# A change to a kernel

A Trainium2 kernel in raw Bass. Each change is traced through the code before it is run; then its result is given, and at the end why.

## The inputs

From the reference program:

~~~python
D_MODEL = 1024
BATCH = 1
SEQ = 128
DEPTH = 2
DEC_BATCH = 1
DEC_SEQ = 512
PAST_LEN = 128
GRID_W = 64
N_BRANCH = 4
BRANCH_W = 512
POOL_WINDOWS = (2, 4, 8, 16)
POOL_GROUP = BRANCH_W // len(POOL_WINDOWS)
NAT_HEADS = 8
NAT_HD = 64
NAT_WIN_R = 8
NAT_WIN_C = 16
NAT_QBLK = 16
NAT_KBLK = 2 * NAT_WIN_C
CONV_W = 31
DIFF_HEADS = 4
DIFF_HD = 64
POOL_IN = BRANCH_W
NAT_IN = 3 * NAT_HEADS * NAT_HD
CONV_IN = 2 * BRANCH_W
DIFF_IN = 2 * (DIFF_HEADS * 2 * DIFF_HD) + DIFF_HEADS * 2 * DIFF_HD
IN_COLS = POOL_IN + NAT_IN + CONV_IN + DIFF_IN
PEER_HEADS = 8
PEER_NKEYS = 128
PEER_N = PEER_NKEYS * PEER_NKEYS
PEER_DK = 256
PEER_TOPK = 16
PEER_CHUNK = 128
QBLOCK = 128
ROPE_BASE = 10000.0
EPS = 1e-6
NEG_INF = -1e30
kernel_name = 'hybrid_diffusion_pool_nat_conv_diff_peer_step'
F32 = jnp.float32
~~~

The reference program's inputs, by name, type and shape:

~~~text
x_prompt: float32 [1, 128, 1024]
x_sample: float32 [1, 512, 1024]
cache_nat_k: float32 [1, 2, 128, 8, 64]
cache_nat_v: float32 [1, 2, 128, 8, 64]
cache_diff_k: float32 [1, 2, 128, 4, 2, 64]
cache_diff_v: float32 [1, 2, 128, 4, 128]
c: float32 [1, 1024]
c_ctx: float32 [1024]
w_ada: float32 [2, 1024, 6144]
b_ada: float32 [2, 6144]
norm1_g: float32 [2, 1024]
norm2_g: float32 [2, 1024]
w_in: float32 [2, 1024, 4608]
pool_w: float32 [2, 4, 128, 128]
pool_scale: float32 [2, 512]
nat_q_g: float32 [2, 64]
nat_k_g: float32 [2, 64]
nat_rel_bias: float32 [2, 8, 15, 31]
conv_w: float32 [2, 31, 512]
conv_b: float32 [2, 512]
conv_ln_g: float32 [2, 512]
conv_ln_b: float32 [2, 512]
diff_q_g: float32 [2, 64]
diff_k_g: float32 [2, 64]
diff_lambda_p: float32 [2, 4, 64]
diff_subln_g: float32 [2, 128]
w_branch: float32 [2, 4, 512, 1024]
w_gate: float32 [2, 1024, 4096]
b_gate: float32 [2, 4096]
w_out: float32 [2, 1024, 1024]
peer_w_query: float32 [2, 1024, 2048]
peer_sub_keys: float32 [2, 8, 2, 128, 128]
peer_u: float32 [2, 16384, 1024]
peer_v: float32 [2, 16384, 1024]
~~~

## The kernel

This version passes the check below. Parts that the changes do not touch are left out, as marked.

~~~python
import itertools
from contextlib import ExitStack
import concourse.bass as bass
import numpy as np
from concourse import mybir
F32 = mybir.dt.float32
U32 = mybir.dt.uint32
ALU = mybir.AluOpType
ACT = mybir.ActivationFunctionType
AX_X = mybir.AxisListType.X
ds = bass.ds
P = 128
D = 1024
KD = D // P
SEQ, LAT, PAST = 128, 512, 128
# ... lines 16 to 19 left out
EPS = 1e-6
NEG_INF = -1e30
GRID_W, ROWS = 64, 8
NJ, QB, KB = 4, 16, 32
WIN_C, WIN_R = 16, 8
COL0 = [min(max(j * QB - WIN_C // 2, 0), GRID_W - KB) for j in range(NJ)]
CONV_W = 31
POOL_WINDOWS = (2, 4, 8, 16)
PAD = 16
BW = 512
HEADS, NKEYS, TOPK = 8, 128, 16
NEXP = NKEYS * NKEYS
LOWEST = -3.0e38
PAIRS = HEADS * TOPK
GH = HEADS // 2
# ... lines 35 to 41 stand in the diff
    if _l + 1 < DEPTH:
        PASSES += [("A", _l + 1, 0, NADA)]
    PASSES += [("B", _l, C_MERGE, NCH), ("C", _l, C_OUT, NCH)]
ORDER = [(_s, _l, _c) for _s, _l, _lo, _hi in PASSES for _c in range(_lo, _hi)]
PLACE = {_k: _q for _q, _k in enumerate(ORDER)}
NPOS = len(ORDER)
def chunk_at(s, l, c):
    if s == "L":
        s = "F" if c < C_MERGE else "B"
    return PLACE[s, l, c]
def stored_at(q):
    s, l, c = ORDER[q]
    return NADA * l + c if s == "A" else NADA * DEPTH + NCH * l + c
S_PSC, S_CW, S_CB, S_LG, S_LB, S_SUB, S_BG = 0, 4, 128, 132, 136, 140, 141
NSMALL = 173
QK = [(b, t) for b in ("dq", "dk", "nq", "nk") for t in range(NL)]
LNM_AT, LNV_AT = 6, 11
JOBS = [("diff", h, t) for h in range(4) for t in range(NL)]
JOBS += [("nat", h, j) for h in range(8) for j in range(NL)]
NJOBS = len(JOBS)
NDIFF = 4 * NL
MAPS = [2 if kind == "diff" else 1 for kind, _, _ in JOBS]
MAP0 = [sum(MAPS[:n]) for n in range(NJOBS)]
# ... lines 65 to 74 stand in the diff
PJOBS = [("diff", h) for h in range(4)] + [("nat", h) for h in range(8)]
PMAPS = [2 if kind == "diff" else 1 for kind, _ in PJOBS]
PMAP0 = [sum(PMAPS[:n]) for n in range(len(PJOBS))]
NPJ, NPM = len(PJOBS), sum(PMAPS)
PJOB_AT = {K_ATT + (2 * j if j < 4 else j + 4): j for j in range(NPJ)}
def row_bank(l, n):
    return 1 + 2 * (n % 2) if l else (1, 6, 7)[n]
def gather_of(k):
    return PAIRS + 24 * k // 10
H_SUMS, H_NORM, H_QUERY, H_HN, HSTEPS = 9, 10, 13, 30, 32
HC = 2 * P
def norm_at(t):
    return 24 + 32 * t
ROUTE_FROM = gather_of(PSTEPS - 1) + 4
def half_of(k):
    return 2 + 36 * k // 10
UNIT, ENDS, TURN = {}, {}, {}
_held, _turns = [0] * 8, {"L": 0, "C": 0, "P": 0, "E": 0}
def unit(s, l, u, bank, c=None):
    UNIT[s, l, u] = (bank, _held[bank])
    _held[bank] += 1
    if c is None:
        TURN[s, l, u] = _turns[s]
        _turns[s] += 1
    else:
        ENDS[s, l, u] = chunk_at(s, l, c)
def with_norm(units):
    out = []
    for n, u in enumerate(units):
        out.append(u)
        out += ["lnm"] * (n == LNM_AT) + ["lnv"] * (n == LNV_AT)
# ... lines 106 to 114 stand in the diff
    names += [(u, ends.get(u)) for u in with_norm([f"{b}{t}" for b, t in QK])]
    names += [(f"pw{g}", None) for g in range(4)] + [(f"dr{h}", None) for h in range(4)]
    names += [(f"o{d}", C_OUT + d) for d in range(KD)] + [("q0", C_QUERY)]
    for n in range(1, 16):
        names += [(f"q{n}", C_QUERY + n), (f"s{n - 1}", None)]
    names += [("s15", None)]
    for n, (u, c) in enumerate(names):
        if u == "o0":
            unit("L", l, "rms2", 6)
        unit("L", l, u, 7 if u == "rms1" and l == 0 else n % 4, c)
def second_units(l):
    names = [(f"o{d}", C_OUT + d) for d in range(KD)] + [("rms2", None), ("q0", C_QUERY)]
    for n in range(1, 16):
        names += [(f"q{n}", C_QUERY + n), (f"s{n - 1}", None)]
    names += [("s15", None)]
    for n, (u, c) in enumerate(names):
# ... lines 131 to 139 stand in the diff
        unit("P", l, u, n % 4, c)
    for k in range(K_ATT, K_MERGE):
        if k in PJOB_AT:
            j = PJOB_AT[k]
            for i in range(PMAPS[j]):
                unit("P", l, f"S{j}.{i}", i if PJOBS[j][0] == "diff" else j % 2)
        if k - 3 in PJOB_AT:
            unit("P", l, f"T{PJOB_AT[k - 3]}", 2)
        if k - 4 in PJOB_AT:
            unit("P", l, f"V{PJOB_AT[k - 4]}", 3)
        if k == K_DR:
            unit("P", l, "dr", 3)
    names = [(f"o{d}", C_OUT + d) for d in range(KD)] + [("rms2", None), ("q0", C_QUERY)]
    for n in range(1, 16):
        names += [(f"q{n}", C_QUERY + n), (f"s{n - 1}", None)]
# ... lines 155 to 208 left out
def backbone(nc, xT, cT, w, ada, small, rowg, lamrow, clay, poolw, subk, rope, edge, mask, bias, ckn, ckd,
             cvn, cvd, experts, y_prompt, y_sample, o_nk, o_nv, o_dk, o_dv):
    with ExitStack() as cx:
# ... lines 212 to 219 left out
        arena = sb("arena", [P, 28800])
# ... lines 221 to 244 left out
        def at(tensor, start, *shape):
            n = int(np.prod(shape))
            v = tensor[:, start:start + n]
            if len(shape) == 1:
                return v
            names = "abcd"[:len(shape)]
            return v.rearrange(f"p ({' '.join(names)}) -> p {' '.join(names)}", **dict(zip(names, shape)))
        PADDED = LAT + 2 * PAD
        yT = at(arena, 0, 16, LAT)
        U = at(arena, 4096, 4, PADDED)
        acc = at(arena, 4096 + 4 * PADDED, 4, LAT)
        csqv = at(arena, 4096, 4, LAT)
        xs = at(arena, 0, NL, KD, P)
        A0, B0 = 8320, 15488
        sq = at(arena, A0, NL, KD, P)
        tsq, txs, trstd = at(arena, 6144, KD, P), at(arena, 7168, KD, P), at(T, 2560, P)
        dqT, dkT, dv = at(arena, A0, 4, LAT), at(arena, A0 + 2048, 4, TOK), at(arena, A0 + 4608, 5, BW)
        nqT, nkT = at(arena, B0, 4, LAT), at(arena, B0 + 2048, 4, TOK)
        vwin, nvc = at(arena, B0 + 4608, 8, BW), at(arena, B0 + 8704, BW)
        vst = at(arena, B0 + 4608, 2, BW)
        rstd = at(T, 0, LAT)
        merged = at(arena, 20608, 2, 4096)[:, :, 0:KD * HC].rearrange("p b (k c) -> p b k c", k=KD)
        gt = at(arena, 12416, 2, LAT)
        prod = at(arena, 13440, 2, LAT)
        droots = at(arena, 14464, 4, LAT)
        sq2, xs2 = at(arena, 4096, KD, HC), at(arena, 6144, 2, KD, P)
        rstd2, qst = at(T, 512, HC), at(T, 768, 2, HC)
        sk = at(arena, 26752, 16, NKEYS)
        scores = at(arena, 0, NL, 16, NKEYS)
        rows = at(arena, A0, NS, 2 * D)
# ... lines 275 to 279 left out
        obuf = at(arena, 24704, 2, D)
# ... lines 281 to 288 left out
        lroute, proute = routing(bsb, 256), routing(arena, 26752)
# ... lines 290 to 292 left out
        psq, pxs = at(arena, 0, KD, P), at(arena, 3072, KD, P)
        pdqT, pdkT, pdv = at(arena, 0, 4, P), at(arena, 512, 4, P), at(arena, 1024, BW)
        pnqT, pnkT, pnv = at(arena, 1536, 4, P), at(arena, 2048, 4, P), at(arena, 2560, BW)
        pmerged = at(arena, 3072, KD, P)
        psq2, pxs2 = at(arena, 0, KD, P), at(arena, 1024, KD, P)
        pscores = at(arena, 24704, 16, NKEYS)
        csil32 = at(arena, 28416, KD, 32)
        mrow = [at(arena, 16512, 2, 512), at(arena, 24704, 2, 512)]
        psk = at(arena, 4096, 16, NKEYS)
        pyT = at(arena, 24704, 16, P)
        pU, pacc, pcsq = at(arena, 26752, 4, PP), at(arena, 27392, 4, P), at(arena, 26752, 4, P)
        pwork = [at(arena, 27904 + i * PP, PP) for i in range(3)]
        pgt, pprod = at(arena, 27904, 2, P), at(arena, 28160, 2, P)
        prstd = at(T, 512, P)
        psg, ppt, pqst = at(T, 640, 2, P), at(T, 640, 2, P), at(T, 640, 2, P)
        prs = at(T, 896, P)
        pqsq, pqn = at(T, 1024, 512), at(T, 1536, 2, 512)
        pprob = at(T, 1024, 2, 2, P)
        pdsq, pdroots = at(T, 1536, 512), at(T, 2048, 512)
# ... lines 312 to 318 stand in the diff
        w_done = [sem(f"w_done{i}") for i in range(RING)]
        free = [sem(f"bank_free{i}") for i in range(8)]
        turn = {s: sem(f"unit_{s}") for s in "LCPE"}
        const_in, ctab, pool_own, x_in = sem("const_in"), sem("ctab"), sem("pool_own"), sem("x_in")
        csil_zero, csil_ok, ada_ok = sem("csil_zero"), sem("csil_ok"), sem("ada_ok")
        ada_row, ada_rows, ada_cols = sem("ada_row"), sem("ada_rows"), sem("ada_cols")
        dve_own, act_own = sem("dve_own"), sem("act_own")
        p_x, p_param, p_lam, p_sq, p_root, p_h = [sem(n) for n in ("p_x", "p_param", "p_lam", "p_sq", "p_root", "p_h")]
        p_lamsum, p_lamexp, p_uzero, p_conv, p_diff = [sem(n) for n in ("p_lamsum", "p_lamexp", "p_uzero", "p_conv", "p_diff")]
        p_qsq, p_qms, p_qroot, p_qfin, p_qevac, p_state = [sem(n) for n in ("p_qsq", "p_qms", "p_qroot", "p_qfin", "p_qevac", "p_state")]
        p_cen, p_csq, p_croot, p_cnorm, p_yconv = [sem(n) for n in ("p_cen", "p_csq", "p_croot", "p_cnorm", "p_yconv")]
        p_max, p_exp, p_prob, p_pt, p_out = [sem(n) for n in ("p_max", "p_exp", "p_prob", "p_pt", "p_out")]
        p_dsq, p_droot, p_ydiff = sem("p_dsq"), sem("p_droot"), sem("p_ydiff")
        p_half, p_gate, p_br, p_merged, p_subk = [sem(n) for n in ("p_half", "p_gate", "p_br", "p_merged", "p_subk")]
        p_idx, p_top, p_gexp, p_gok = sem("p_idx"), sem("p_top"), sem("p_gexp"), sem("p_gok")
# ... lines 334 to 341 left out
        vb_out, vb_in = [sem(f"vb_out{i}") for i in range(2)], sem("vb_in")
# ... lines 343 to 353 left out
        def bank(key, cols=512):
            return ps[:, UNIT[key][0], 0:cols]
# ... lines 356 to 358 left out
        def free_of(key):
            return free[UNIT[key][0]]
# ... lines 361 to 374 left out
        def wait_unit(eng, key):
            if key in ENDS:
                eng.wait_ge(w_done[ENDS[key] % RING], ENDS[key] // RING + 1)
            else:
                eng.wait_ge(turn[key[0]], TURN[key] + 1)
        def row_of(i):
            return prow0[i % 3] if i < EARLY else prow[i % NP]
# ... lines 382 to 410 left out
        def _(gp):
# ... lines 412 to 451 left out
            def prompt_mixer(l):
# ... lines 453 to 461 left out
                yield K_RMS1
                gp.memset(pU, 0.0).then_inc(p_uzero, 1)
                yield K_RMS1
                own.link(gp.memset(at(arena, 27904, 3 * PP), 0.0))
                for g, win in enumerate(POOL_WINDOWS):
                    yield K_POOL + g
                    wait_freed(gp, ("P", l, f"pl{g}"))
                    pause(gp)
                    own.link(gp.tensor_copy(pwork[0][:, PAD:PAD + SEQ], pyT[:, g, :]))
                    yield K_POOL + g
                    for means in pool_means(*pwork, SEQ, g, win):
                        yield K_POOL + g
# ... lines 474 to 486 left out
            for l in range(DEPTH):
                gp.wait_ge(h_ready, 24 * l + KD)
                if l == 0:
                    wait_unit(gp, ("P", 0, "s15"))
                pause(gp)
                gp.memset(U, 0.0).then_inc(u_zero, 1)
                own.link(gp.memset(at(bsb, 0, 3, PADDED), 0.0))
                gp.dma_start(dkT[:, :, LAT:TOK], ckd[l]).then_inc(ctx_in, 16)
                gp.dma_start(nkT[:, :, LAT:TOK], ckn[l]).then_inc(ctx_in, 16)
                gp.dma_start(dv[:, NL, :], cvd[l]).then_inc(ctx_in, 16)
                gp.dma_start(nvc, cvn[l]).then_inc(ctx_in, 16)
                work = [at(bsb, i * PADDED, PADDED) for i in range(3)]
                for g, win in enumerate(POOL_WINDOWS):
                    wait_freed(gp, ("L", l, f"pl{g}"))
                    pause(gp)
                    own.link(gp.tensor_copy(work[0][:, PAD:PAD + LAT], yT[:, g, :]))
                    for means in pool_means(*work, LAT, g, win):
# ... lines 504 to 513 stand in the diff
                    gp.indirect_dma_start(row_of(i), None, experts,
                                          bass.IndirectOffsetOnAxis(ap=peidx[:, i:i + 1], axis=0)).then_inc(p_row0[i % 3], 16)
                gp.wait_ge(p_acc, l * PAIRS + EARLY)
                pause(gp)
                vg = vscr.rearrange("(r c) n -> r c n", c=GRID_W)
                for j in range(NJ):
                    for half in range(2):
                        for r in range(4):
                            gp.dma_start(vwin[32 * r:32 * r + 32, 2 * j + half, :],
                                         vg[4 * half + r, COL0[j]:COL0[j] + KB, :]).then_inc(vb_in, 16)
                for h in range(8):
                    if h >= 2:
                        gp.wait_ge(m_ready, l * NMAPS + MAP0[NDIFF + NL * (h - 1)])
                    pause(gp)
                    bh = at(bsb, (h % 2) * 1024, NJ, ROWS * KB)
# ... lines 529 to 535 left out
                gp.wait_ge(p_idx, 2 * (l + 1))
# ... lines 537 to 569 left out
        def _(act):
            own = Chain(act, act_own)
            act.wait_ge(ctab, 16)
            act.wait_ge(csil_zero, 1)
            act.activation(csil32[:, :, 0:2], csil[:], ACT.Silu).then_inc(csil_ok, 1)
            def modulation_rows(l, n):
                act.wait_ge(ada_row, ADA_GROUPS * l + n + 1)
                need(act, ada_cols, ADA_GROUPS * l + n - 1)
                act.activation(mrow[l][:, n % 2, :], ps[:, row_bank(l, n), :], ACT.Copy).then_inc(ada_rows, 1)
            def prompt_mixer(l):
                def u(name):
                    return ("P", l, name)
                for k in range(PSTEPS):
                    if k == K_RMS1 + 1:
                        wait_freed(act, u("rms1"))
                        act.activation(prstd, prstd, ACT.Sqrt).then_inc(p_root, 1)
# ... lines 586 to 598 stand in the diff
                    if k in (K_DV + 3, K_NV + 3):
                        name, dst, out = (u("dv"), pdv, o_dv) if k == K_DV + 3 else (u("nv"), pnv, o_nv)
                        wait_unit(act, name)
                        need(act, p_state, 64 * l)
                        act.activation(dst, bank(name), ACT.Copy).then_inc(free_of(name), 1)
                        wait_freed(act, name)
                        pause(act)
                        act.dma_start(out[l * P:(l + 1) * P], dst).then_inc(p_state, 16)
                    for b, name in enumerate(PQK):
                        e = K_QK + 4 * b + 3
                        if k == e:
                            wait_unit(act, u(name))
                            if b:
                                act.wait_ge(p_qms, 4 * l + b)
                            act.activation(pqsq, bank(u(name)), ACT.Square).then_inc(p_qsq, 1)
# ... lines 614 to 616 left out
                        if k == e + 3:
                            wait_unit(act, u("t" + name))
                            dst = {"dq": pdqT, "dk": pdkT, "nq": pnqT, "nk": pnkT}[name]
                            op = act.activation(dst.rearrange("p h c -> p (h c)"), bank(u("t" + name)), ACT.Copy)
                            op.then_inc(free_of(u("t" + name)), 1)
# ... lines 622 to 628 left out
                    if k == K_PW:
                        wait_unit(act, u("pw"))
                        for g in range(4):
                            op = act.activation(pyT[:, g, :], bank(u("pw"))[:, g * P:(g + 1) * P], ACT.Copy, scale=sm[:, S_PSC + g:S_PSC + g + 1])
                            if g < 3:
                                own.tick(op)
                        op.then_inc(free_of(u("pw")), 1)
# ... lines 636 to 646 left out
                    if j is not None:
# ... lines 648 to 654 left out
                        for i in range(PMAPS[j]):
                            act.wait_ge(p_exp, l * NPM + PMAP0[j] + i + 1)
                            act.sem_inc(free_of(u(f"S{j}.{i}")), 1)
                    j = PJOB_AT.get(k - 3)
                    if j is not None:
                        wait_unit(act, u(f"T{j}"))
                        act.activation(ppt[:, j % 2, :], bank(u(f"T{j}"), P), ACT.Copy).then_inc(free_of(u(f"T{j}")), 1)
                    j = PJOB_AT.get(k - 4)
                    if j is not None:
# ... lines 664 to 667 left out
                        act.activation(pyT[lo:hi, row, :], bank(u(f"V{j}"), P)[lo:hi, :], ACT.Copy).then_inc(free_of(u(f"V{j}")), 1)
# ... lines 669 to 674 left out
                    if K_MERGE <= k < K_OUT:
                        s = k - K_MERGE
                        dp, i, dd = s // 8, s % 8 // 2, s % 2
                        wait_used(act, "P", l, C_MERGE + 12 * dp + 3 * i + dd)
# ... lines 679 to 691 left out
                    if 0 <= n < 16:
# ... lines 693 to 695 left out
                        act.activation(pqst[:, n % 2, :], bank(u(f"q{n}"), P), ACT.Copy).then_inc(free_of(u(f"q{n}")), 1)
                    if k == K_HN + 1:
                        wait_unit(act, u("hnb"))
                        for i, name in enumerate(("hna", "hnb")):
                            act.activation(htok(NL)[:, i * 512:(i + 1) * 512], bank(u(name)), ACT.Copy).then_inc(free_of(u(name)), 1)
# ... lines 701 to 706 left out
            def prompt_weights(l, which):
                for i in which:
# ... lines 709 to 714 left out
                    act.activation(weight_of(i), g, ACT.Copy, scale=pgate[:, i:i + 1]).then_inc(p_w, 1)
            mixer = prompt_mixer(0)
            for _ in range(K_RMS1 + 2):
# ... lines 718 to 730 left out
                act.activation(trstd, trstd, ACT.Sqrt).then_inc(tile_root, 1)
            modulation_rows(0, 0)
            squares_at = [K_MERGE + 20 + 2 * t for t in range(NL)]
            for k in range(K_RMS1 + 2, PSTEPS):
                next(mixer)
                if k in squares_at:
                    t = squares_at.index(k)
                    if t == 0:
                        act.wait_ge(x_in, 48)
                    act.activation(sq[:, t], x_sb[:, t], ACT.Square).then_inc(sq_ready, 1)
                if k == K_FRONT + 1:
                    first_root()
                if k in (K_ADA + 11, K_ADA + 23):
                    modulation_rows(0, 1 if k == K_ADA + 11 else 2)
# ... lines 745 to 758 stand in the diff
                for t in range(NL):
                    wait_unit(act, u(f"nv{t}"))
                    if t >= 2:
                        act.wait_ge(vb_out[t % 2], 32 * l + 16)
                    act.activation(vst[:, t % 2, :], bank(u(f"nv{t}")), ACT.Copy).then_inc(free_of(u(f"nv{t}")), 1)
                    wait_freed(act, u(f"nv{t}"))
                    pause(act)
                    act.dma_start(vscr[t * P:(t + 1) * P, :], vst[:, t % 2, :]).then_inc(vb_out[t % 2], 16)
                NQ = len(QK)
                def qk_square(n):
                    b, t = QK[n]
                    wait_unit(act, u(f"{b}{t}"))
                    if n >= 2:
                        act.wait_ge(qk_ms, NQ * l + n - 1)
# ... lines 773 to 778 left out
                def qk_out(n):
# ... lines 780 to 783 left out
                    if b == "nq":
                        for r in range(2):
                            s4 = src[:, :, r * 64:(r + 1) * 64].rearrange("p h (j c) -> p h j c", c=QB)
                            d4 = dst.rearrange("p h (j c) -> p h j c", c=P)[:, :, :, (2 * t + r) * QB:(2 * t + r + 1) * QB]
                            op = act.activation(d4, s4, ACT.Copy)
                            if r == 0:
                                own.tick(op)
                    else:
                        op = act.activation(dst[:, :, t * P:(t + 1) * P], src, ACT.Copy)
# ... lines 793 to 800 left out
                def conv_silu():
                    act.wait_ge(cnorm, l + 1)
                    for c in range(4):
                        kw = dict(scale=sm[:, S_LG + c:S_LG + c + 1], bias=sm[:, S_LB + c:S_LB + c + 1])
                        op = act.activation(yT[:, 4 + c, :], acc[:, c, :], ACT.Silu, **kw)
# ... lines 806 to 824 left out
                for g in range(4):
                    wait_unit(act, u(f"pw{g}"))
                    act.activation(yT[:, g, :], bank(u(f"pw{g}")), ACT.Copy, scale=sm[:, S_PSC + g:S_PSC + g + 1]).then_inc(free_of(u(f"pw{g}")), 1)
# ... lines 828 to 835 left out
                def job_out(n):
# ... lines 837 to 839 left out
                    if kind == "diff":
                        op = act.activation(yT[:, 12 + h, t * P:(t + 1) * P], src, ACT.Copy)
                    else:
                        lo = 64 * (h % 2)
                        row = yT[lo:lo + 64, 8 + h // 2, :]
                        dst = row.rearrange("p (r c) -> p r c", c=GRID_W)[:, :, t * QB:(t + 1) * QB]
                        op = act.activation(dst, src[lo:lo + 64, :].rearrange("p (r c) -> p r c", c=QB), ACT.Copy)
                    op.then_inc(o_evac, 1)
                for n, (kind, h, t) in enumerate(JOBS):
# ... lines 849 to 853 left out
                    act.activation(at(T, 2560, TOK)[:, 0:width], src, ACT.Copy).then_inc(pt_evac, 1)
# ... lines 855 to 860 left out
                for h in range(4):
                    act.activation(at(T, h * LAT, LAT), yT[:, 12 + h, :], ACT.Square).then_inc(dsq, 1)
# ... lines 863 to 865 left out
                for s in range(32):
                    dp, i, dd = s // 8, s % 8 // 2, s % 2
                    wait_used(act, "L", l, C_MERGE + 12 * dp + 3 * i + dd)
# ... lines 869 to 879 left out
                for n in range(16):
# ... lines 881 to 883 left out
                    act.activation(qst[:, n % 2, :], bank(u(f"q{n}"), HC), ACT.Copy).then_inc(free_of(u(f"q{n}")), 1)
                    prompt_weights(l, prompt_rows_at("query", n))
                def take_norm(t):
                    key = ("E", l, f"hn{t}")
                    wait_unit(act, key)
                    act.activation(htok(t), both(key), ACT.Copy).then_inc(free_of(key), 1)
                def second_half():
                    def c(name):
                        return ("C", l, name)
                    for k in range(HSTEPS):
# ... lines 894 to 900 left out
                        if 0 <= n < 16:
# ... lines 902 to 904 left out
                            act.activation(qst[:, n % 2, :], bank(c(f"q{n}"), HC), ACT.Copy).then_inc(free_of(c(f"q{n}")), 1)
# ... lines 906 to 914 left out
                def expert_weight(t, i):
# ... lines 916 to 920 left out
                    own.link(act.activation(wcol[:, i:i + 1], gel[:, i:i + 1], ACT.Copy, scale=gate[:, t % 2, i:i + 1]))
                    if n >= ND:
                        act.wait_ge(v_done, n - ND + 1)
                    act.activation(diag[:, n % ND, :], pair[:], ACT.Copy, scale=wcol[:, i:i + 1]).then_inc(diag_ok, 1)
                def y_out(t):
                    act.wait_ge(v_done, (l * NL + t + 1) * PAIRS)
                    act.activation(htok(t), ps[:, 6:8, :].rearrange("p b c -> p (b c)"), ACT.Copy).then_inc(y_taken, 1)
                def give(t, n):
# ... lines 929 to 932 left out
                    act.activation(obuf[:, n % 2, :], both(key), ACT.Copy).then_inc(free_of(key), 1)
# ... lines 934 to 966 left out
        def _(v):
# ... lines 968 to 1062 left out
            def prompt_mixer(l):
# ... lines 1064 to 1066 left out
                def u(name):
                    return ("P", l, name)
# ... lines 1069 to 1073 left out
                def shifted(which, xs_at):
# ... lines 1075 to 1077 left out
                    op.then_inc(p_h, 1)
                for k in range(PSTEPS):
                    if k in (K_RMS1, K_RMS2):
                        name = u("rms1" if k == K_RMS1 else "rms2")
                        wait_unit(v, name)
                        v.tensor_scalar(prstd, bank(name, P), 1.0 / D, EPS, ALU.mult, ALU.add).then_inc(free_of(name), 1)
                    if k == K_RMS1 + 1:
                        inverse(1)
                        normed(pxs)
                        v.wait_ge(p_param, 64 * (l + 1))
                        v.wait_ge(p_lam, 16 * (l + 1))
                        own.link(v.tensor_tensor(plamx, plam[:, :, 0, :], plam[:, :, 1, :], ALU.mult))
                        own.link(v.tensor_reduce(lam[:, 0:2], plamx, AX_X, ALU.add))
                        v.sem_inc(p_lamsum, 1)
                        own.tick(v.tensor_scalar(rg[:, 0:64], rg[:, 0:64], 0.125, None, ALU.mult))
                        own.tick(v.tensor_scalar(rg[:, 128:192], rg[:, 128:192], 0.125, None, ALU.mult))
                        own.tick(v.tensor_scalar(S(S_BG, 32), S(S_BG, 32), 0.5, None, ALU.mult))
                        own.link(v.tensor_tensor(lam[:, 5:6], S(S_SUB), cl[:, 1:2], ALU.mult))
                    if k == K_RMS1 + 2:
                        shifted(1, pxs)
                    if k == K_RMS1 + 3:
# ... lines 1099 to 1105 stand in the diff
                        wait_unit(v, u(f"ca{c}"))
                        wait_freed(v, u(f"cb{c}"))
                        v.tensor_tensor(pU[:, c, PAD:PAD + SEQ], bank(u(f"ca{c}"), P), psg[:, c % 2, :], ALU.mult).then_inc(free_of(u(f"ca{c}")), 1)
                    if k >= K_TAPS:
                        for t, c in itertools.islice(taps, TAPS):
                            if t:
                                v.wait_ge(dve_own, tap[c])
                                own.tick(v.scalar_tensor_tensor(pacc[:, c, :], pU[:, c, 1 + t:1 + t + SEQ], S(S_CW + c * CONV_W + t), pacc[:, c, :], ALU.mult, ALU.add))
                            else:
                                wait_freed(v, u(f"ca{c}"))
                                own.tick(v.tensor_scalar(pacc[:, c, :], pU[:, c, 1:1 + SEQ], S(S_CW + c * CONV_W), S(S_CB + c), ALU.mult, ALU.add))
                            tap[c] = own.n
                            if (t, c) == (CONV_W - 1, 3):
                                assert k < K_LNM - 1
                                own.wait()
                                v.sem_inc(p_conv, 1)
                    for b, name in enumerate(PQK):
                        e = K_QK + 4 * b + 3
# ... lines 1124 to 1128 left out
                        if k == e + 1:
# ... lines 1130 to 1139 left out
                            v.tensor_tensor(qn, src, stp[:, 16 + o:24 + o].unsqueeze(2).broadcast_to([P, 8, 64]), ALU.mult).then_inc(free_of(u(name)), 1)
# ... lines 1141 to 1143 left out
                    if k == K_LNM:
                        wait_unit(v, u("lnm"))
                        v.scalar_tensor_tensor(pacc, bank(u("lnm"), P).unsqueeze(1).broadcast_to([P, 4, P]), -1.0 / BW, pacc, ALU.mult, ALU.add).then_inc(free_of(u("lnm")), 1)
                        wait_freed(v, u("lnm"))
                        v.sem_inc(p_cen, 1)
                    if k == K_LNV:
                        wait_unit(v, u("lnv"))
                        v.tensor_scalar(prs, bank(u("lnv"), P), 1.0 / BW, EPS, ALU.mult, ALU.add).then_inc(free_of(u("lnv")), 1)
# ... lines 1152 to 1174 left out
                    if k == K_DR:
                        wait_unit(v, u("dr"))
                        v.wait_ge(p_state, 64 * (l + 1))
                        v.tensor_scalar(pdroots, bank(u("dr")), 1.0 / P, EPS, ALU.mult, ALU.add).then_inc(free_of(u("dr")), 1)
# ... lines 1179 to 1183 left out
                    if K_MERGE <= k < K_OUT:
# ... lines 1185 to 1187 left out
                        if dd:
                            wait_used(v, "P", l, C_MERGE + 12 * dp + 3 * i + 2)
# ... lines 1190 to 1202 left out
                    if K_OUT <= k < K_OUT + KD:
# ... lines 1204 to 1206 left out
                        v.scalar_tensor_tensor(xp[:, d, :], bank(name, P), mod[:, l, 16 + d, 1:2], xp[:, d, :], ALU.mult, ALU.add).then_inc(free_of(name), 1)
# ... lines 1208 to 1212 left out
                    if 0 <= n < 16:
                        name = u(f"s{n}")
                        wait_unit(v, name)
                        v.tensor_copy(pscores[:, n, :], bank(name, P)).then_inc(free_of(name), 1)
                    yield
            def prompt_route(l):
                for k in range(12, 16):
                    wait_freed(v, ("P", l, f"s{k}"))
                for g in range(2):
                    yield from route(l, proute, pscores[:, 8 * g:8 * g + 8, :], peidx[:, GP * g:GP * (g + 1)], pgate[:, GP * g:GP * (g + 1)],
                                     p_idx, p_top, lambda: need(v, p_acc, l * PAIRS))
# ... lines 1224 to 1226 left out
            def prompt_dot(l, i):
# ... lines 1228 to 1234 left out
                e = row_of(i)[:, 0:D]
                d = stp[:, i:i + 1] if i < EARLY else pdots[:, i:i + 1]
                v.tensor_tensor_reduce(e, e, htok(NL), 1.0, 0.0, ALU.mult, ALU.add, d).then_inc(p_dot, 1)
            def prompt_add(l, i):
                v.wait_ge(p_w, l * PAIRS + i + 1)
                row = row_of(i)[:, D:2 * D]
# ... lines 1241 to 1250 left out
            def mean_square(name, r):
                wait_unit(v, name)
                v.tensor_scalar(r, bank(name, r.shape[1]), 1.0 / D, EPS, ALU.mult, ALU.add).then_inc(free_of(name), 1)
# ... lines 1254 to 1286 left out
            for _ in range(K_RMS1 + 2):
# ... lines 1288 to 1290 left out
            for k in range(K_RMS1 + 2, PSTEPS):
# ... lines 1292 to 1296 left out
            for l in range(DEPTH):
                S = lambda a, n=1: sm[:, a:a + n]
                def u(name):
                    return ("L", l, name)
# ... lines 1301 to 1304 left out
                def add_output(s, b, d):
# ... lines 1306 to 1308 left out
                    v.scalar_tensor_tensor(x3, tiles(bank(name, HC)), mod[:, l, 16 + d, 0:1], x3, ALU.mult, ALU.add).then_inc(free_of(name), 1)
                def take_scores(s, b, n):
                    name = (s, l, f"s{n}")
                    wait_unit(v, name)
                    v.tensor_copy(scores[:, 2 * b:2 * b + 2, n, :], tiles(bank(name, HC))).then_inc(free_of(name), 1)
# ... lines 1314 to 1318 left out
                for c in range(4):
# ... lines 1320 to 1322 left out
                    wait_freed(v, u(f"cb{c}"))
                    v.tensor_tensor(U[:, c, PAD:PAD + LAT], bank(u(f"ca{c}")), at(T, 512 + 512 * (c % 2), LAT), ALU.mult).then_inc(free_of(u(f"ca{c}")), 1)
# ... lines 1325 to 1343 left out
                def qk_norm(n):
# ... lines 1345 to 1353 left out
                    v.tensor_tensor(qn, src, st[:, 16 + o:24 + o].unsqueeze(2).broadcast_to([P, 8, 64]), ALU.mult).then_inc(free_of(name), 1)
# ... lines 1355 to 1372 left out
                def conv_centre():
                    wait_unit(v, u("lnm"))
                    v.scalar_tensor_tensor(acc, bank(u("lnm")).unsqueeze(1).broadcast_to([P, 4, LAT]), -1.0 / BW, acc, ALU.mult, ALU.add).then_inc(free_of(u("lnm")), 1)
                    wait_freed(v, u("lnm"))
                    v.sem_inc(cen_ok, 1)
                def conv_variance():
                    wait_unit(v, u("lnv"))
                    v.tensor_scalar(rs, bank(u("lnv")), 1.0 / BW, EPS, ALU.mult, ALU.add).then_inc(free_of(u("lnv")), 1)
# ... lines 1381 to 1431 left out
                for h in range(4):
                    wait_unit(v, u(f"dr{h}"))
                    v.tensor_scalar(droots[:, h, :], bank(u(f"dr{h}")), 1.0 / P, EPS, ALU.mult, ALU.add).then_inc(free_of(u(f"dr{h}")), 1)
                for h in range(4):
# ... lines 1436 to 1438 left out
                    v.scalar_tensor_tensor(yT[:, 12 + h, :], yT[:, 12 + h, :], lam[:, 5:6], r, ALU.mult, ALU.mult).then_inc(y_diff, 1)
                for s in range(32):
                    dp, i, dd = s // 8, s % 8 // 2, s % 2
                    v.wait_ge(gate_evac, 32 * l + s + 1)
                    if dd:
                        wait_used(v, "L", l, C_MERGE + 12 * dp + 3 * i + 2)
# ... lines 1445 to 1501 left out
                def add_experts(key, t):
# ... lines 1503 to 1507 left out
                    op.then_inc(free_of(key), 1)
                def dot_row(t, i):
# ... lines 1510 to 1515 left out
                    e = rows[:, n % NS, 0:D]
# ... lines 1517 to 1584 left out
        def _(pe):
# ... lines 1586 to 1610 left out
            def project(key, c, cols, src):
                s, l = key[0:2]
                wait_chunk(pe, s, l, c)
                claim(pe, key)
                for k in range(KD):
                    mm = pe.matmul(bank(key, cols), chunk_of(s, l, c)[:, k * P:(k + 1) * P], src(k), start=(k == 0), stop=(k == KD - 1))
                mm.then_inc(used(s, l, c), 1)
            def sums(key, cols, parts):
                claim(pe, key)
                for i, x in enumerate(parts):
                    mm = pe.matmul(bank(key, cols), ones[:], x, start=(i == 0), stop=(i == len(parts) - 1))
                mm.then_inc(turn[key[0]], 1)
            def turned(key, parts):
                claim(pe, key)
                for i, x in enumerate(parts):
                    mm = pe.transpose(both(key)[:, i * P:(i + 1) * P], x, ident[:])
                mm.then_inc(turn[key[0]], 1)
            def prompt_mixer(l):
                def u(name):
                    return ("P", l, name)
                def h_of(k):
                    return hp[:, k, :]
                for k in range(PSTEPS):
# ... lines 1634 to 1645 stand in the diff
                        q, c = (k - K_DV) % 4, C_V + k - K_DV
                        wait_chunk(pe, "P", l, c)
                        if q == 0:
                            claim(pe, name)
                        for kk in range(2):
                            d = 2 * q + kk
                            mm = pe.matmul(bank(name), hp[:, d, :], chunk_of("P", l, c)[:, kk * 512:(kk + 1) * 512],
                                           start=(d == 0), stop=(d == KD - 1), skip_group_check=True)
                        mm.then_inc(used("P", l, c), 1)
                    for b, name in enumerate(PQK):
                        if k == K_QK + 4 * b + 6:
                            pe.wait_ge(p_qfin, 4 * l + b + 1)
                            key = u("t" + name)
                            claim(pe, key)
# ... lines 1660 to 1701 left out
                    if K_MERGE <= k < K_OUT:
# ... lines 1703 to 1712 left out
                        c = C_MERGE + 12 * dp + 3 * i + dd
# ... lines 1714 to 1717 left out
                        c = C_MERGE + 12 * dp + 3 * i + 2
# ... lines 1719 to 1723 left out
                    if K_OUT <= k < K_OUT + KD:
                        if k == K_OUT:
                            pe.wait_ge(p_merged, l + 1)
                        project(u(f"o{k - K_OUT}"), C_OUT + k - K_OUT, P, lambda d: pmerged[:, d, :])
# ... lines 1728 to 1731 left out
                    if 0 <= n < 16:
                        if n == 0:
                            pe.wait_ge(p_h, 2 * l + 2)
                        project(u(f"q{n}"), C_QUERY + n, P, h_of)
# ... lines 1736 to 1763 left out
            for _ in range(K_RMS1 + 2):
# ... lines 1765 to 1768 left out
            for k in range(K_RMS1 + 2, PSTEPS):
# ... lines 1770 to 1776 left out
            for l in range(DEPTH):
                def u(name):
                    return ("L", l, name)
                def h_in(k):
                    return h_sb[:, 0:NL, k, :]
                def token_units(name, c0):
                    for t in range(NL):
                        key = u(f"{name}{t}")
                        claim(pe, key)
                        for q in range(4):
                            if t == 0:
                                wait_chunk(pe, "L", l, c0 + q)
                            for kk in range(2):
                                k = 2 * q + kk
                                mm = pe.matmul(bank(key), h_sb[:, t, k, :], chunk_of("L", l, c0 + q)[:, kk * 512:(kk + 1) * 512],
                                               start=(k == 0), stop=(k == KD - 1))
                            if t == NL - 1:
                                mm.then_inc(used("L", l, c0 + q), 1)
                        if t < NL - 1:
                            mm.then_inc(turn["L"], 1)
                        yield
# ... lines 1798 to 1808 stand in the diff
                NQ = len(QK)
                def qk_units():
                    for i, b in enumerate(PQK):
                        yield from token_units(b, C_QK + 4 * i)
                def qk_transpose(n):
                    pe.wait_ge(qk_fin, NQ * l + n + 1)
                    need(pe, qk_evac, NQ * l + n - 1)
                    qn = at(T, 1024 + (n % 2) * 512, 4, P)
                    for h in range(4):
                        mm = pe.transpose(ps[:, 6 + n % 2, h * P:(h + 1) * P], qn[:, h, :], ident[:])
                    mm.then_inc(qk_tr, 1)
                for n, _u in enumerate(qk_units()):
                    if n >= 2:
                        qk_transpose(n - 2)
                    if n == LNM_AT:
# ... lines 1824 to 1830 left out
                for g in range(4):
# ... lines 1832 to 1834 left out
                    pe.matmul(bank(key), pw_sb[:, g, :], yT[:, g, :], start=True, stop=True).then_inc(turn["L"], 1)
# ... lines 1836 to 1904 left out
                for s in range(32):
# ... lines 1906 to 1909 left out
                    c = C_MERGE + 12 * dp + 3 * i + dd
                    wait_chunk(pe, "L", l, c)
                    for k in range(KD):
                        mm = pe.matmul(ps[:, s % 2, :], chunk_of("L", l, c)[:, k * P:(k + 1) * P], h_in(k), start=(k == 0), stop=(k == KD - 1))
                    mm.then_inc(used("L", l, c), 1)
                    c = C_MERGE + 12 * dp + 3 * i + 2
                    wait_chunk(pe, "L", l, c)
                    for k in range(4):
                        mm = pe.matmul(ps[:, 2 + s % 2, :], chunk_of("L", l, c)[:, (dd * 4 + k) * P:(dd * 4 + k + 1) * P], yT[:, 4 * i + k, :], start=(k == 0), stop=(k == 3))
# ... lines 1919 to 1926 left out
                def query_step(s, b, n):
                    if n < 16:
# ... lines 1929 to 1932 left out
                        project((s, l, f"q{n}"), C_QUERY + n, HC, src)
# ... lines 1934 to 1942 left out
                def second_half():
                    for k in range(HSTEPS):
                        if k < KD:
                            project(("C", l, f"o{k}"), C_OUT + k, HC, lambda d: merged[:, 1, d, :])
# ... lines 1947 to 1955 left out
                for d in range(KD):
                    project(u(f"o{d}"), C_OUT + d, HC, lambda k: merged[:, 0, k, :])
# ... lines 1958 to 1986 left out
                for t in range(NL):
                    if t:
                        pe.wait_ge(y_taken, l * NL + t)
                    for i in range(PAIRS):
                        n = (l * NL + t) * PAIRS + i
                        pe.wait_ge(diag_ok, n + 1)
                        for half in range(2):
                            for g in range(2):
                                tok = slice(64 * g, 64 * g + 64)
                                mm = pe.matmul(ps[64 * half:64 * half + 64, 6 + g, :], diag[tok, n % ND, :], rows[tok, n % NS, D + half * 512:D + (half + 1) * 512],
# ... lines 1997 to 2018 left out
def _col_chunks(m):
    n = m.shape[1] // P
    return m.reshape(KD, P, n, P).transpose(2, 1, 0, 3).reshape(n, P, 1024)
def _row_chunks(m):
    n = m.shape[1] // 512
    return m.reshape(4, 2, P, n, 512).transpose(3, 0, 2, 1, 4).reshape(4 * n, P, 1024)
def _chans(v):
    return v.reshape(-1, P).T
def kernel(**inputs):
    import concourse.bacc as bacc
    from concourse.bass_utils import run_bass_kernel_spmd
    a = {k: np.asarray(x) for k, x in inputs.items()}
    order = (0, 2, 1, 3)
    stream, small, rowg, lamrow = [a["w_ada"][l].reshape(KD, P, 3, 2, 1024).transpose(2, 0, 3, 1, 4).reshape(NADA, P, 1024) for l in range(DEPTH)], [], [], []
    for l in range(DEPTH):
# ... lines 2034 to 2042 stand in the diff
        wb = a["w_branch"][l].reshape(4, 4, P, 4, 2, P)
        for dp in range(4):
            for i in order:
                parts += [wg[8 * i + 2 * dp:8 * i + 2 * dp + 2], wb[i, :, :, dp].transpose(1, 2, 0, 3).reshape(1, P, 1024)]
        parts += [_col_chunks(a["w_out"][l]), _col_chunks(a["peer_w_query"][l])]
        stream.append(np.concatenate(parts))
        small.append(np.concatenate([
            _chans(a["pool_scale"][l]),
            a["conv_w"][l].reshape(CONV_W, 4, P).transpose(2, 1, 0).reshape(P, 4 * CONV_W),
            _chans(a["conv_b"][l]), _chans(a["conv_ln_g"][l]), _chans(a["conv_ln_b"][l]), _chans(a["diff_subln_g"][l]),
            _chans(a["b_gate"][l].reshape(4, D)[list(order)]),
        ], axis=1))
        rowg.append(np.broadcast_to(np.concatenate([a[n][l] for n in ("nat_q_g", "nat_k_g", "diff_q_g", "diff_k_g")]), (P, 256)))
        lamrow.append(np.broadcast_to(a["diff_lambda_p"][l].reshape(256), (P, 256)))
    lam_init = [0.8 - 0.6 * float(np.exp(-0.3 * l)) for l in range(DEPTH)]
# ... lines 2058 to 2087 left out
    arrays = {
# ... lines 2089 to 2098 left out
        "experts": np.concatenate([a["peer_u"].reshape(-1, D), a["peer_v"].reshape(-1, D)], axis=1),
    }
    arrays = {k: np.ascontiguousarray(v) for k, v in arrays.items()}
    outs = {"y_prompt": (SEQ, D), "y_sample": (LAT, D), "o_nk": (DEPTH * SEQ, BW), "o_nv": (DEPTH * SEQ, BW),
# ... lines 2103 to 2108 left out
    return (r["y_prompt"].reshape(1, SEQ, D), r["y_sample"].reshape(1, LAT, D),
            r["o_nk"].reshape(1, DEPTH, SEQ, 8, 64), r["o_nv"].reshape(1, DEPTH, SEQ, 8, 64),
            r["o_dk"].reshape(1, DEPTH, SEQ, 4, 2, 64), r["o_dv"].reshape(1, DEPTH, SEQ, 4, 128))
~~~

## The check

Each version is built for the chip and then run in the instruction-level simulator with its race detector on. The run must end, and the outputs must be finite and agree with the reference within bounds. A version can fail by a data race, a semaphore race, a deadlock, NaN or inf, wrong values, a read of memory that it has not written, or a refusal by the build. The simulator fills memory that was never written with NaN and refuses most reads of bytes that still belong to an earlier tile. The race detector takes semaphore waits and drains, with what follows from them, as order. Queue order serves between TensorE's matmuls and transposes, except in the row-tile case below; on another engine it does not order a compute instruction's write after an earlier compute instruction's read, whatever the distance. It also counts as data races, when nothing orders them, two engines on one PSUM bank and 32-partition quadrant, reads included; two matmuls from different row tiles of one tiling mode into one bank and quadrant; and two Pool instructions in which different Q7 cores both read or both write the same 16 partitions, the cores being counted from each operand's start partition. A wait on an engine's compute instruction covers its earlier compute instructions. Most reads of SBUF or PSUM bytes last written under another tensor's name are refused, padding included.

## Change 1, to the kernel above

~~~diff
--- before.py
+++ after.py
@@ -35,7 +35,7 @@
 GP = PAIRS // 2
 RING = 6
 NADA, ADA_GROUPS = 48, 3
-C_CONV, C_POOL, C_V, C_QK, C_MERGE, C_OUT, C_QUERY, NCH = 0, 8, 12, 20, 36, 84, 92, 108
+C_POOL, C_CONV, C_V, C_QK, C_MERGE, C_OUT, C_QUERY, NCH = 0, 4, 12, 20, 36, 84, 92, 108
 PASSES = [("A", 0, 0, 16), ("P", 0, 0, C_MERGE), ("A", 0, 16, NADA), ("P", 0, C_MERGE, NCH)]
 for _l in range(DEPTH):
     PASSES += [("P", _l, 0, NCH)] * (_l > 0) + [("F", _l, 0, C_MERGE)]
@@ -65,10 +65,10 @@
 NMAPS = sum(MAPS)
 MAP_JOB = [(n, i) for n in range(NJOBS) for i in range(MAPS[n])]
 assert NJOBS == NADA
-K_RMS1, K_CONV, K_POOL, K_DV, K_NV, K_QK = 1, 4, 12, 16, 20, 24
+K_RMS1, K_POOL, K_CONV, K_DV, K_NV, K_QK = 1, 4, 8, 16, 20, 24
 K_LNM, K_PW, K_LNV, K_ATT = 42, 43, 44, 46
 K_DR, K_MERGE, K_OUT, K_RMS2, K_QUERY, K_HN, PSTEPS = 59, 66, 98, 107, 110, 127, 129
-K_TAPS, TAPS = K_POOL, 5
+K_TAPS, TAPS = K_DV, 5
 K_ADA = K_QK + 16
 K_FRONT = K_QUERY + 2
 PQK = ("dq", "dk", "nq", "nk")
@@ -106,9 +106,9 @@
     return out
 def latent_units(l):
     names = [("rms1", None)] * (l == 0)
+    names += [(f"pl{g}", C_POOL + g) for g in range(4)]
     for c in range(4):
         names += [(f"cb{c}", C_CONV + 2 * c), (f"ca{c}", C_CONV + 2 * c + 1)]
-    names += [(f"pl{g}", C_POOL + g) for g in range(4)]
     for i, b in enumerate(("dv", "nv")):
         names += [(f"{b}{t}", C_V + 4 * i + 3 if t == NL - 1 else None) for t in range(NL)]
     ends = {f"{b}{NL - 1}": C_QK + 4 * i + 3 for i, b in enumerate(PQK)}
@@ -131,9 +131,9 @@
         unit("C", l, u, n % 4, c)
 def prompt_units(l):
     names = [("rms1", None)]
+    names += [(f"pl{g}", C_POOL + g) for g in range(4)]
     for c in range(4):
         names += [(f"cb{c}", C_CONV + 2 * c), (f"ca{c}", C_CONV + 2 * c + 1)]
-    names += [(f"pl{g}", C_POOL + g) for g in range(4)]
     names += [("dv", C_V + 3), ("nv", C_V + 7), ("dq", C_QK + 3), ("dk", C_QK + 7), ("tdq", None), ("nq", C_QK + 11),
               ("tdk", None), ("nk", C_QK + 15), ("tnq", None), ("tnk", None), ("lnm", None), ("pw", None), ("lnv", None)]
     for n, (u, c) in enumerate(names):
@@ -312,7 +312,7 @@
         plam = at(T, 1024, 2, 2, 64)
         plamx = at(T, 1280, 2, 64)
         prow = [at(arena, a, 2 * D) for a in (16512, 18560, 10368, 14464)]
-        prow0 = [at(arena, a, 2 * D) for a in (20096, 22144, 24704)]
+        prow0 = [at(arena, a, 2 * D) for a in (22144, 24704, 20096)]
         yacc0, yacc = at(arena, 27392, D), at(arena, 22656, D)
         pdots, pgel, pwcol = at(T, 2048, PAIRS), at(T, 2176, PAIRS), at(T, 2304, PAIRS)
         w_load = [sem(f"w_load{i}") for i in range(RING)]
@@ -504,10 +504,13 @@
                         pass
                     gp.tensor_tensor(yT[:, g, :], means[:, PAD:PAD + LAT], work[0][:, PAD:PAD + LAT], ALU.subtract).then_inc(pool_d, 1)
                     gp.wait_ge(pool_d, 4 * l + g + 1)
-                for i in range(2):
-                    gp.wait_ge(vb_out[i], 32 * (l + 1))
                 gp.wait_ge(p_idx, 2 * l + 1)
                 for i in range(EARLY):
+                    if i == 1:
+                        gp.wait_ge(p_idx, 2 * (l + 1))
+                    if i == 2:
+                        for h in range(2):
+                            gp.wait_ge(vb_out[h], 32 * (l + 1))
                     if i >= 3:
                         gp.wait_ge(p_acc, l * PAIRS + i - 2)
                     pause(gp)
@@ -586,13 +589,13 @@
                     if k == K_RMS1 + 2:
                         act.wait_ge(p_lamsum, l + 1)
                         act.activation(lam[:, 2:4], lam[:, 0:2], ACT.Exp).then_inc(p_lamexp, 1)
-                    if K_CONV <= k < K_POOL and (k - K_CONV) % 2 == 0:
+                    if K_CONV <= k < K_DV and (k - K_CONV) % 2 == 0:
                         c = (k - K_CONV) // 2
                         wait_unit(act, u(f"cb{c}"))
                         if c >= 2:
                             wait_freed(act, u(f"ca{c - 2}"))
                         act.activation(psg[:, c % 2, :], bank(u(f"cb{c}"), P), ACT.Sigmoid).then_inc(free_of(u(f"cb{c}")), 1)
-                    if K_POOL <= k < K_DV:
+                    if K_POOL <= k < K_CONV:
                         name = u(f"pl{k - K_POOL}")
                         wait_unit(act, name)
                         act.activation(pyT[:, k - K_POOL, :], bank(name, P), ACT.Copy).then_inc(free_of(name), 1)
@@ -745,14 +748,14 @@
             for l in range(DEPTH):
                 def u(name):
                     return ("L", l, name)
+                for g in range(4):
+                    wait_unit(act, u(f"pl{g}"))
+                    act.activation(yT[:, g, :], bank(u(f"pl{g}")), ACT.Copy).then_inc(free_of(u(f"pl{g}")), 1)
                 for c in range(4):
                     wait_unit(act, u(f"cb{c}"))
                     if c >= 2:
                         act.wait_ge(u_ready, 4 * l + c - 1)
                     act.activation(at(T, 512 + 512 * (c % 2), LAT), bank(u(f"cb{c}")), ACT.Sigmoid).then_inc(free_of(u(f"cb{c}")), 1)
-                for g in range(4):
-                    wait_unit(act, u(f"pl{g}"))
-                    act.activation(yT[:, g, :], bank(u(f"pl{g}")), ACT.Copy).then_inc(free_of(u(f"pl{g}")), 1)
                 for t in range(NL):
                     wait_unit(act, u(f"dv{t}"))
                     act.activation(dv[:, t, :], bank(u(f"dv{t}")), ACT.Copy).then_inc(free_of(u(f"dv{t}")), 1)
@@ -1099,7 +1102,7 @@
                         v.wait_ge(p_lamexp, l + 1)
                         own.link(v.tensor_tensor(lam[:, 4:5], lam[:, 3:4], lam[:, 2:3], ALU.subtract))
                         own.link(v.tensor_tensor(lam[:, 4:5], lam[:, 4:5], cl[:, 0:1], ALU.subtract))
-                    if K_CONV <= k < K_POOL and (k - K_CONV) % 2:
+                    if K_CONV <= k < K_DV and (k - K_CONV) % 2:
                         c = (k - K_CONV) // 2
                         if c == 0:
                             v.wait_ge(p_uzero, l + 1)
@@ -1634,12 +1637,12 @@
                     if k == K_RMS1:
                         pe.wait_ge(p_sq, 2 * l + 1)
                         sums(u("rms1"), P, [psq[:, d, :] for d in range(KD)])
-                    if K_CONV <= k < K_POOL:
-                        if k == K_CONV:
-                            pe.wait_ge(p_h, 2 * l + 1)
+                    if k == K_POOL:
+                        pe.wait_ge(p_h, 2 * l + 1)
+                    if K_CONV <= k < K_DV:
                         c = (k - K_CONV) // 2
                         project(u(f"ca{c}" if (k - K_CONV) % 2 else f"cb{c}"), C_CONV + k - K_CONV, P, h_of)
-                    if K_POOL <= k < K_DV:
+                    if K_POOL <= k < K_CONV:
                         project(u(f"pl{k - K_POOL}"), C_POOL + k - K_POOL, P, h_of)
                     if K_DV <= k < K_QK + 16:
                         name = u(("dv", "nv", *PQK)[(k - K_DV) // 4])
@@ -1798,11 +1801,11 @@
                 def h_first(k):
                     pe.wait_ge(h_ready, 24 * l + k + 1)
                     return h_in(k)
+                for g in range(4):
+                    project(u(f"pl{g}"), C_POOL + g, 512, h_in if g else h_first)
                 for c in range(4):
-                    project(u(f"cb{c}"), C_CONV + 2 * c, 512, h_in if c else h_first)
+                    project(u(f"cb{c}"), C_CONV + 2 * c, 512, h_in)
                     project(u(f"ca{c}"), C_CONV + 2 * c + 1, 512, h_in)
-                for g in range(4):
-                    project(u(f"pl{g}"), C_POOL + g, 512, h_in)
                 for i, name in enumerate(("dv", "nv")):
                     for _u in token_units(name, C_V + 4 * i):
                         pass
@@ -2034,9 +2037,9 @@
         wi = a["w_in"][l]
         parts = []
         ca, cb = _col_chunks(wi[:, 2048:2560]), _col_chunks(wi[:, 2560:3072])
+        parts.append(_col_chunks(wi[:, 0:512]))
         for c in range(4):
             parts += [cb[c:c + 1], ca[c:c + 1]]
-        parts.append(_col_chunks(wi[:, 0:512]))
         for s in (4096, 1536, 3072, 3584, 512, 1024):
             parts.append(_row_chunks(wi[:, s:s + 512]))
         wg = _col_chunks(a["w_gate"][l])
~~~

### Trace

Step 1. The diff in order.
- Constants: C_POOL 8 to 0, C_CONV 0 to 4. K_POOL 12 to 4, K_CONV 4 to 8, K_TAPS 12 to 16.
- `latent_units` and `prompt_units`: `pl0..3` come before `cb/ca`, which alters PSUM banks and `ENDS`.
- `prow0`: starts (20096, 22144, 24704) become (22144, 24704, 20096).
- Pool queue: the `vb_out` waits move from before row 0 to row 2; row 1 gains `p_idx >= 2*(l+1)`.
- ACT, DVE and PE prompt ranges follow the new K values; the latent ACT and PE loops swap; `h_first` goes to `pl0`.
- Host: the `wi[:, 0:512]` chunks are stacked first.

Step 2. Do chunk contents match their consumers? The host now stacks four `_col_chunks(wi[:, 0:512])`, then cb0, ca0, ..., ca3, then the row chunks. Chunks 0 to 3 are pool, 4 to 11 conv, and 12 is still `C_V`. PE projects `C_POOL + k - K_POOL` for k=4..7, giving 0..3, and `C_CONV + k - K_CONV` for k=8..15, giving 4..11. Conv alternates cb on even offsets and ca on odd ones, as stacked. The latent loop consumes 0..3, then 4, 5, ..., 11. Ring order and consumption order are both ascending.

Step 3. Banks. In the prompt rms1 is n=0; pl0..pl3 get banks 1, 2, 3, 0; cb0 1, ca0 2, ..., ca3 n=12 bank 0; dv is n=13, bank 1, unchanged since thirteen units still precede it. Latent l=0 has the same pattern, with rms1 forced to bank 7. Latent l=1 starts pl0 on bank 0 and cb0 on bank 0 again. `_held` counts follow list order, and PE claims in that order. `TURN` numbers only count units without chunks, and their order did not change.
Raw use: `row_bank(0, 0)` is bank 1. The first A pass precedes the rest of P, and pl0 on bank 1 follows `pe.wait_ge(p_h, 2 * l + 1)` at k == K_POOL. cb0 had the same bank and wait. ACT is the reader of both the modulation row and pl0. Groups 1 and 2 use banks 6 and 7, which no P projection takes.

Step 4. The h wait. Latent `h_in if g else h_first` makes pl0 wait for h_ready 24l+1..24l+8, and every later projection follows on PE. In the prompt, k=4 waits for p_h, whose increment V issues at k=3. Nothing projects h earlier.

Step 5. Conv taps start at k=16. There are 31*4 = 124, five per step: the last has index 123, and 123//5 = 24, so k=40. The assert asks k < K_LNM - 1 = 41, and 40 passes. `p_conv` is then raised before lnm at 42. ca3 is projected at k=15 and consumed by V at 15; the taps wait with `wait_freed(v, u(f"ca{c}"))`. One more step of delay would have broken the assert.

Step 6. pyT (24704..26752) is now written at k=4 instead of 12. Does something still read it? For l=0 no printed user precedes it. For l=1 the region held `merged[:, 1]`, read by PE in the `C` o-units. `half_of(31)` = 2+111 = 113, while prompt step 4 has `gather_of(4)` = 128+9 = 137. PE reads merged earlier in its order than it projects pl0, and ACT waits for pl0. Layer 0's pscores and early rows were consumed before that. mrow[1] belongs to the A pass of layer 1, before B and C.
psg moves later, over T 640..896; ppt and pqst come much later still.

Step 7. The latent pool evacuation writes yT rows 0..3 (arena 0..2048) without conv's u_ready waits in front. Live bytes there could be xs (0..4096), pxs2 or latent scores. PE's pl0 waits all eight h_ready counts, so V has finished reading xs and, in its own order, earlier scores. In layer 0 PE's psq2 read precedes, pxs2 was read before p_h 2, and the pdv state DMA is covered by V's `p_state, 64 * (l + 1)`. U starts at 4096, so no overlap with the pool rows.

Step 8. Rows in the new order. Row 0: 22144..24192. vst is 20096..21120 (2*512), nkT ends at 20096, nvc begins at 24192: disjoint. So dropping vb_out for row 0 exposes no vst bytes. In layer 1 the old users include yacc at 22656..23680, `vwin`, the end of `merged[:, 0]`, and perhaps the tail of the expert rows (NS is left out). Yacc must be folded into xp before prompt layer 1 begins, long before p_idx reaches 3. The latent expert rows are finished before their sums feed h, and the Pool queue waited for `h_ready, 24 * l + KD` and for all pl units. Later vwin DMAs still wait for `p_acc, l * PAIRS + EARLY`.

Step 9. Row 1: 24704..26752, exactly pscores. Second-group routing reads columns 8..15, 25728..26752. The added wait, `p_idx` 2(l+1), orders both groups' index results before the gather. A wait on a V compute instruction covers its earlier compute instructions. The body of `route` is left out; the open question is whether it reads scores after raising p_idx. The index is the product of those scores, and gates come from top values (p_top), so a later read looks unlikely. proute begins at 26752, where the row ends.

Step 10. Row 2: 20096..22144 overlaps vst. Before it, both `vb_out[h]` reach 32*(l+1), meaning both stores of each buffer landed. Each vb_out increment of 16 is followed by a wait before slot reuse, so counts do not mix. Rows 3 and on reuse slots i%3 after p_acc i-2: row 3 waits for row 0's add. Semaphore `p_row0[i % 3]` and slot stay paired through `row_of`.

Step 11. Can the new p_idx wait deadlock? V's second group would have to need row 1, or something Pool issues after it. U's u_zero and the pool differences are issued before the gathers. In the passing version row 2 landed on 24704 behind p_idx 2l+1, the vb_out waits and the Pool queue's earlier waits, so those waits must already have implied the second group's reads, likely vb_out among them. They come before any early row, hence V finishes those reads without any row.

Step 12. Pool in the prompt: `yield K_POOL + g` now names steps 4..7, where ACT evacuates pl0..pl3 at the same k. pU memset and pwork memset yield at K_RMS1, still earlier. pwork is 27904..28384, below csil32 at 28416. Yields stay nondecreasing. V's `p_uzero` wait at conv c=0, k=9, comes after the memset. The gather that Pool holds back is beyond what PE needs to reach that step, a relation already there at step 12.

Step 13. Weighing. The reorder is carried through host stacking, chunk constants, units and all engines. The riskiest new access is the row 1 gather onto pscores, closed by `gp.wait_ge(p_idx, 2 * (l + 1))`; next is row 2 over vst, closed by the moved vb_out waits. What remains is unseen text in `route` and the Pool driver. The forecast is a pass, with a data race as the likeliest alternative.

Verdict before the run: it passes the check (chance of passing: 84 in 100).

### Result

The version passed the check. It also gave the right result on a Trainium2 chip.

## Why change 1 passed

A near version failed with a data race:

~~~text
RaceCondition: Single-core race (core 0)
WRITE(arena) without proper synchronization with prior op READ(arena) which is DVE instruction #429, but this WRITE is only synchronized with DVE instructions through #428. The current op is SDMA packets on SWDGE queue 0 (qPoolDynamic) engines 0,1,2,3,4,5,6,7,8,9,10,11,12,13,14,15 (#18 on engine 0).
Prior Instruction I-19138 : DVE Max out=[dt.float32@arena_set+26752:[[28800, 128], [1, 8]]] in=[dt.float32@arena_set+25728:[[28800, 128], [1, 128]]]  update:S[dve_own]++1
[cut]
~~~

From that version to this one:

~~~diff
--- before.py
+++ after.py
@@ -507,4 +507,6 @@
                 gp.wait_ge(p_idx, 2 * l + 1)
                 for i in range(EARLY):
+                    if i == 1:
+                        gp.wait_ge(p_idx, 2 * (l + 1))
                     if i == 2:
                         for h in range(2):
~~~

The weakest place is early row 1. `prow0` now gives it 24704..26752, which is exactly `pscores` (16 × 128 columns). `gp.wait_ge(p_idx, 2 * l + 1)` covers only the first routing group. Columns 8 to 15, starting at 25728, belong to the second.

In the kernel before the change, 24704 was row 2, and both `vb_out` waits stood before every row. The `vb_out` waits now stand at `i == 2`, so row 1 needs an order of its own: `if i == 1: gp.wait_ge(p_idx, 2 * (l + 1))`.

The near version lacks just that wait. Its message names a SWDGE write to arena that nothing orders after DVE #429, a Max reading `arena_set+25728`, the first score block of group two. The message does not print the write's address; it is likely the row 1 gather.

Row 0 at 22144..24192 misses both `vst` (20096..21120) and `pscores`. Row 2 at 20096..22144 overlaps `vst` and keeps both `vb_out` waits. The taps also fit: 124 at five a step from k=16 end at k=40, inside `assert k < K_LNM - 1`.

The deciding rule is the check's: a write needs an order from semaphore waits or drains, with what follows from them, after another engine's earlier read of the same bytes. The added line supplies it.

The trace in hindsight. Step 9 decided it: it matched row 1 with `pscores`, found the second group's reads at 25728..26752 and named the wait that orders them. The near version's message shows this very hazard when the wait is absent. The recount holds for banks, 123//5 = 24, 113 against 137, and the arena ranges.

Step 9 rested on the omitted body of `route` for the claim that scores are not read after `p_idx`. Step 11 inferred from the passing kernel that `vb_out` implies the second group's reads; the printed lines do not show that order. The pass settles both doubts, late score reads and deadlock, for the simulator; the chip run gave the right result.

To carry over. When a rotation of buffer addresses is combined with moving a wait later in a gather loop, list for each iteration which earlier readers its new address overlaps and which remaining wait covers the last of them, counting each routing group's increment separately.
